# A change to a kernel

A Trainium2 kernel in Tile for eight cores. Each change is traced through the code before it is run; then its result is given, and at the end why.

## The inputs

From the reference program:

~~~python
D_MODEL = 1024
BATCH = 1
SEQ = 256
DEPTH = 1
HEAD_DIM = 64
FOX_HEADS = 6
DIL_CONFIGS = ((128, 1), (512, 4), (2048, 16))
DIL_HEADS_PER_GROUP = 2
DIL_GROUPS = len(DIL_CONFIGS)
DIL_HEADS = DIL_HEADS_PER_GROUP * DIL_GROUPS
MEM_HEADS = 4
MEM_LEN = 256
FOX_W = FOX_HEADS * HEAD_DIM
DIL_W = DIL_HEADS * HEAD_DIM
MEM_W = MEM_HEADS * HEAD_DIM
N_BRANCHES = 3
QBLK = 128
DBLK = 128
T5_BUCKETS = 32
T5_MAX_EXACT = T5_BUCKETS // 2
T5_MAX_DISTANCE = 2048
N_EXPERTS = 32
TOP_K = 4
D_FF_EXPERT = D_MODEL
SWIGLU_LIMIT = 7.0
SWIGLU_ALPHA = 1.702
EBLK = 128
LN_EPS = 1e-5
DEEPNORM_ALPHA = (2 * DEPTH) ** 0.25
DEEPNORM_BETA = (8 * DEPTH) ** -0.25
OFF_FOX_QKV = 0
OFF_FOX_F = OFF_FOX_QKV + 3 * FOX_W
OFF_DIL_QKV = OFF_FOX_F + FOX_HEADS
OFF_MEM_Q = OFF_DIL_QKV + 3 * DIL_W
OFF_GATES = OFF_MEM_Q + MEM_W
D_IN = OFF_GATES + N_BRANCHES * D_MODEL
kernel_name = 'hybrid_fox_dilated_mem_moe_block'
~~~

The reference program's inputs, by name, type and shape, before any split over the cores:

~~~text
x: bfloat16 [1, 256, 1024]
mem: bfloat16 [1, 256, 1024]
w_in: bfloat16 [1, 1024, 5638]
b_fgate: bfloat16 [1, 6]
t5_bias: bfloat16 [32, 6]
w_mem_kv: bfloat16 [1, 1024, 512]
w_br_fox: bfloat16 [1, 384, 1024]
w_br_dil: bfloat16 [1, 384, 1024]
w_br_mem: bfloat16 [1, 256, 1024]
w_out: bfloat16 [1, 1024, 1024]
ln1_g: bfloat16 [1, 1024]
ln1_b: bfloat16 [1, 1024]
w_router: bfloat16 [1, 1024, 32]
b_router: bfloat16 [1, 32]
w_exp_in: bfloat16 [1, 32, 1024, 2048]
b_exp_in: bfloat16 [1, 32, 2048]
w_exp_out: bfloat16 [1, 32, 1024, 1024]
b_exp_out: bfloat16 [1, 32, 1024]
ln2_g: bfloat16 [1, 1024]
ln2_b: bfloat16 [1, 1024]
~~~

## The kernel

This version passes the check below.

~~~python
import math
import numpy as np
import ml_dtypes
from concourse import bass, mybir
BF = mybir.dt.bfloat16
F32 = mybir.dt.float32
ALU = mybir.AluOpType
ACT = mybir.ActivationFunctionType
AX = mybir.AxisListType
GROUPS = [list(range(8))]
NEG = -1.0e30
ALPHA = 2.0 ** 0.25
C = 64
NOV = 192
TAIL = ((0, 512), (512, 256), (768, 256))
AXES = ("core_a", "core_b", "hbm")
def input_shard_spec():
    return {
        "w_br_fox": (None, None, AXES),
        "w_br_dil": (None, None, AXES),
        "w_br_mem": (None, None, AXES),
        "w_out": (None, AXES, None),
        "w_exp_in": (None, AXES, None, None),
        "b_exp_in": (None, AXES, None),
        "w_exp_out": (None, AXES, None, None),
        "b_exp_out": (None, AXES, None),
    }
def _bucket(dist):
    d = np.asarray(dist, dtype=np.int32)
    nf = np.maximum(d, 16).astype(np.float32)
    large = 16 + (np.log(nf / np.float32(16)) / np.float32(math.log(2048 / 16)) * np.float32(16)).astype(np.int32)
    large = np.minimum(large, 31)
    return np.where(d < 16, d, large)
def _bias_tables():
    t = np.zeros((8, 33, 512), np.float32)
    i = np.arange(512)
    d = 255 - i
    for c in range(8):
        if c < 3:
            ok = d >= 0
        elif c < 6:
            dil = (1, 4, 16)[c - 3]
            ok = (d >= 0) & (d % dil == 0) & (d // dil <= 128)
            b = _bucket(np.clip(d, 0, None))
            for k in range(512):
                if ok[k]:
                    t[c, b[k], k] = 1.0
        else:
            ok = np.ones(512, bool)
        t[c, 32] = np.where(ok, 0.0, NEG)
    return t.astype(ml_dtypes.bfloat16)
def _percore():
    f = np.zeros((8, 128, 4), np.float32)
    p = np.arange(128)
    for c in range(8):
        f[c, :, 0] = (p // 16 == c)
        f[c, :, 1] = -1.0 if c < 3 else 0.0
    return f.astype(np.float32)
def kernel(tc, ins, outs):
    nc = tc.nc
    ET = mybir.EngineType
    with tc.manual_schedule(engines={ET.SP, ET.PE}):
        _body(tc, ins, outs)
def _body(tc, ins, outs):
    nc = tc.nc
    ET = mybir.EngineType
    v, s, g, pe, sp = nc.vector, nc.scalar, nc.gpsimd, nc.tensor, nc.sync
    out = outs[0]
    x = ins["x"][0]
    mem = ins["mem"][0]
    w_in = ins["w_in"][0]
    w_mem = ins["w_mem_kv"][0]
    pc_d = nc.inline_tensor(_percore(), name="pc_tab")
    oht_d = nc.inline_tensor(_bias_tables(), name="oht_tab")
    per = tc.alloc_tile_pool(name="per", bufs=1)
    ex0 = tc.alloc_tile_pool(name="ex0", bufs=1)
    att = tc.alloc_tile_pool(name="att", bufs=1)
    psA = tc.alloc_tile_pool(name="psA", bufs=1, space=bass.MemoryType.PSUM)
    drm = tc.alloc_tile_pool(name="drm", bufs=1, space=bass.MemoryType.DRAM)
    def ps(shape, dt=F32, tag="b", bufs=None):
        return psA.tile(shape, dt, tag=tag, bufs={"b": 3, "c": 4, "w": 1}[tag], name=tag)
    big = []
    def bound(i, depth):
        if len(big) >= depth:
            tc.add_manual_dep(i.ins, big[-depth].ins.name,
                              mybir.DependencyInfo(mybir.DependencyClass.Sync, mybir.DependencyReason.DATA),
                              reason="bound the DMA backlog")
        big.append(i)
    def W(val, lo, hi):
        return nc.s_assert_within(val, lo, hi, skip_runtime_bounds_check_because="bounded by core index")
    x_sb = att.tile([128, 2, 1024], BF, name="x_sb")
    srct = att.tile([128, 2, 1024], BF, name="srct")
    xr = x.rearrange("(c p) d -> p c d", p=128)
    mr = mem.rearrange("(c p) d -> p c d", p=128)
    bound(sp.dma_start(out=x_sb[:], in_=xr), 5)
    ones = per.tile([128, 128], BF, name="ones")
    onesb = ones
    v.memset(ones[:], 1.0)
    idt = per.tile([128, 4, 128], BF, name="idt")
    ident, flip, ntri, ustr = (idt[:, i, :] for i in range(4))
    nones = att.tile([128, 128], BF, name="nones")
    v.memset(nones[:], -1.0)
    g.affine_select(ident, ones[:], pattern=[[-1, 128]], compare_op=ALU.is_equal, fill=0.0, base=0, channel_multiplier=1)
    g.affine_select(ntri, nones[:], pattern=[[1, 128]], compare_op=ALU.is_ge, fill=0.0, base=0, channel_multiplier=-1)
    g.affine_select(flip, ones[:], pattern=[[1, 128]], compare_op=ALU.is_equal, fill=0.0, base=-127, channel_multiplier=1)
    iot = per.tile([128, C], BF, name="iot")
    g.iota(iot[:], pattern=[[1, C]], base=1, channel_multiplier=0, allow_small_or_imprecise_dtypes=True)
    iota1 = iot[:]
    pid = sp.partition_id()
    is3 = (pid >= 3)
    is6 = (pid >= 6)
    oht = att.tile([33, 512], BF, name="oht")
    tab = att.tile([33, 2], BF, name="tab")
    pc = att.tile([128, 4], F32, name="pc")
    wf = att.tile([128, 8, 2], BF, name="wf")
    bfg = att.tile([1, 2], BF, name="bfg")
    wq = att.tile([128, 8, 128], BF, name="wq")
    wk = att.tile([128, 8, 128], BF, name="wk")
    wv = att.tile([128, 8, 128], BF, name="wv")
    wg = att.tile([128, 8, 3, 128], BF, name="wg")
    wbr = att.tile([128, 8, 128], BF, name="wbr")
    wo = att.tile([128, 1024], BF, name="wo")
    B = att.tile([128, 2, 384], BF, name="B")
    vec = att.tile([2, 512], BF, name="vec")
    vd = drm.tile([2, 512], BF, name="vd")
    vdap = vd[:]
    br = per.tile([128, 32], BF, name="br")
    b1 = per.tile([128, 2048], BF, name="b1")
    b2 = per.tile([128, 1024], BF, name="b2")
    v.memset(tab[:], 1.0)
    v.memset(oht[:], 0.0)
    v.memset(wf[:], 0.0)
    g.memset(B[:], 0.0)
    g.memset(srct[:], 0.0)
    v.memset(br[:], 0.0)
    v.memset(b1[:], 0.0)
    v.memset(b2[:], 0.0)
    ldum = per.tile([128, 1], F32, name="ldum")
    v.memset(ldum[:], 1.0)
    s.activation(ldum[:], ldum[:], ACT.Softplus)
    qoff = W(sp.snap(pid * 128 + is3 * (1158 - 384) + is6 * (2310 - 1158 - 384)), 0, 2438)
    koff = W(sp.snap(qoff * (1 - is6)), 0, 1414)
    moff = W(sp.snap((pid - 6) * is6 * 128), 0, 128)
    lt6 = sp.snap(1 - is6)
    ge6 = sp.snap(is6 * 1)
    toff = W(sp.snap((pid - 3) * 2 * is3 * (1 - is6)), 0, 4)
    foff = W(sp.snap(1152 + pid * 2 * (1 - is3)), 1152, 1156)
    boff = W(sp.snap(pid * 2 * (1 - is3)), 0, 4)
    def kp(ap):
        return ap.rearrange("(k p) n -> p k n", p=128)
    def after(i, j):
        tc.add_manual_dep(i.ins, j.ins.name, mybir.DependencyInfo(mybir.DependencyClass.Sync, mybir.DependencyReason.DATA),
                          reason="waits for the load of the other branch")
    def on6(dst, sr):
        return sp.dma_start(out=dst, in_=sr, cond=(ge6 != 0))
    def on0(dst, sr, a_):
        b_ = sp.dma_start(out=dst, in_=sr, cond=(lt6 != 0))
        tc.declare_no_dep(b_.ins, a_.ins, reason="one of the two runs")
        bound(b_, 4)
    sp.dma_start(out=tab[0:32, :], in_=ins["t5_bias"][:, bass.ds(toff, 2)])
    sp.dma_start(out=oht[:], in_=oht_d[bass.ds(pid, 1), :, :].rearrange("o p n -> (o p) n"), cond=(lt6 != 0))
    bound(sp.dma_start(out=wq[:], in_=kp(w_in[:, bass.ds(qoff, 128)])), 4)
    sp.dma_start(out=wf[:], in_=kp(w_in[:, bass.ds(foff, 2)]), cond=(lt6 != 0))
    wka = on6(wk[:], kp(w_mem[:, bass.ds(moff, 128)]))
    sp.dma_start(out=bfg[:], in_=ins["b_fgate"][:, bass.ds(boff, 2)])
    on0(wk[:], kp(w_in[:, bass.ds(koff + 384, 128)]), wka)
    sp.dma_start(out=srct[:], in_=mr, cond=(ge6 != 0))
    wva = on6(wv[:], kp(w_mem[:, bass.ds(moff + 256, 128)]))
    sp.dma_start(out=pc[:], in_=pc_d[bass.ds(pid, 1), :, :].rearrange("o p n -> (o p) n"))
    on0(wv[:], kp(w_in[:, bass.ds(koff + 768, 128)]), wva)
    XS = att.tile([128, 2, 8, 256], BF, name="XS")
    xT = XS[:, 0]
    selp = pe.snap(pe.partition_id() >= 6)
    selp = W(selp, 0, 1)
    sTk = [XS[:, bass.ds(selp, 1), k, :].rearrange("p o n -> p (o n)") for k in range(8)]
    def transp(dst, sr):
        for q in range(2):
            p_ = ps([128, 4, 256], BF)
            for kk in range(4):
                for ch in range(2):
                    pe.transpose(p_[:, kk, ch * 128:(ch + 1) * 128], sr[:, ch, (q * 4 + kk) * 128:(q * 4 + kk + 1) * 128], ident)
            if q == 0:
                v.tensor_copy(dst[:, q * 4:q * 4 + 4, :], p_[:])
            else:
                s.copy(dst[:, q * 4:q * 4 + 4, :], p_[:])
    G4T = per.tile([128, 256], BF, name="G4T")
    v.memset(G4T[:], 0.0)
    def warm(n):
        pw = ps([128, 512], tag="w")
        for _ in range(n):
            pe.matmul(pw[:], lhsT=ident, rhs=idt[:].rearrange("p a b -> p (a b)"), start=True, stop=True)
    pt = ps([2, 512], tag="c")
    pe.matmul(pt[:], lhsT=tab[:], rhs=oht[:], start=True, stop=True)
    v.tensor_copy(vec[:], pt[:])
    transp(XS[:, 0], x_sb)
    for b in range(3):
        if b == 0:
            sp.dma_start(out=vd[:], in_=vec[:])
        if b == 2:
            sp.dma_start(out=B[:], in_=bass.AP(vdap.tensor, vdap.offset, [[1, 128], [512, 2], [1, 384]]), cond=(lt6 != 0))
        bound(sp.dma_start(out=wg[:, :, b, :], in_=kp(w_in[:, bass.ds(pid * 128 + 2566 + b * 1024, 128)])), 4)
    for nm_, h0, nh in (("w_br_fox", 0, 3), ("w_br_dil", 3, 3), ("w_br_mem", 6, 2)):
        bound(sp.dma_start(out=wbr[:, h0:h0 + nh, :], in_=ins[nm_][0].rearrange("(h p) n -> p h n", p=128)), 5)
    bound(sp.dma_start(out=wo[:], in_=ins["w_out"][0]), 5)
    lnq = per.tile([4, 4, 256], BF, name="lnq")
    for i, nm_ in enumerate(("ln1_g", "ln1_b", "ln2_g", "ln2_b")):
        g.dma_start(out=lnq[:, i, :], in_=ins[nm_][0].rearrange("(q f) -> q f", q=4))
    wr = per.tile([128, 4, 64], BF, name="wr")
    g.dma_start(out=wr[:], in_=ins["w_router"][0].rearrange("(q p j) n -> p q (j n)", q=4, j=2))
    g.dma_start(out=br[0:1, :], in_=ins["b_router"][:, :])
    g.dma_start(out=b1[0:4, :], in_=ins["b_exp_in"][0])
    g.dma_start(out=b2[0:4, :], in_=ins["b_exp_out"][0])
    w1v = ins["w_exp_in"][0]
    w2v = ins["w_exp_out"][0]
    def load_expert(pool, e):
        w1 = pool.tile([128, 8, 2048], BF, name=f"w1_{e}", tag=f"w1_{e % 3}")
        w2 = pool.tile([128, 8, 1024], BF, name=f"w2_{e}", tag=f"w2_{e % 3}")
        kk = 4 if e == 3 else 2
        dep = 3 if e == 3 else 4
        for nn in (0, 2, 1, 3):
            for k0 in range(0, 8, kk):
                bound(sp.dma_start(out=w1[:, k0:k0 + kk, nn * 512:(nn + 1) * 512],
                                   in_=kp(w1v[e, k0 * 128:(k0 + kk) * 128, nn * 512:(nn + 1) * 512])), dep + 1 if nn == 0 and e in (0, 3) else dep)
        for c0, cw in (TAIL if e == 3 else ((0, 512), (512, 512))):
            kk = 4 if e == 3 else 2
            for k0 in range(0, 8, kk):
                bound(sp.dma_start(out=w2[:, k0:k0 + kk, c0:c0 + cw],
                                   in_=kp(w2v[e, k0 * 128:(k0 + kk) * 128, c0:c0 + cw])), 5 if e == 3 else dep)
        return w1, w2
    Wt = {}
    Wt[0] = load_expert(ex0, 0)
    Wt[1] = load_expert(ex0, 1)
    LG = att.tile([128, 8, 8], F32, name="LG")
    OTA = att.tile([128, 8, 256], BF, name="OTA")
    YR = per.tile([128, 2, 1024], BF, name="YR")
    H = per.tile([128, 2, 1024], BF, name="H")
    GA = per.tile([128, 2, 64], BF, name="GA")
    cctx = tc.collective(replica_groups=GROUPS, shared_outs=[LG[:], OTA[:], YR[:], H[:], GA[:]], sems=12)
    cc = cctx.__enter__()
    S = cc.sems
    def send(i, dst, srct_, **kw):
        return cc.remote_dma_broadcast_einops(dst, srct_, remote_sem=S[i], **kw)
    def xchg(i, dst, srct_, **kw):
        inc = send(i, dst, srct_, **kw)
        cc.wait_inc(S[i], inc, acquire=[dst])
    def hilo(name, p_, scale):
        hi = att.tile([128, 256], BF, name=name + "h")
        lo = att.tile([128, 256], BF, name=name + "l")
        v.tensor_scalar(hi[:], p_[:], scale, None, op0=ALU.mult)
        v.scalar_tensor_tensor(lo[:], in0=p_[:], scalar=scale, in1=hi[:], op0=ALU.mult, op1=ALU.subtract)
        return hi, lo
    p_ = ps([128, 256])
    for k in range(8):
        pe.matmul(p_[:], lhsT=wq[:, k, :], rhs=xT[:, k, :], start=k == 0, stop=k == 7)
    qh, ql = hilo("q", p_, 0.125)
    pf = ps([128, 2, 2])
    for ch in range(2):
        for k in range(8):
            pe.matmul(pf[:, ch, :], lhsT=xT[:, k, ch * 128:(ch + 1) * 128], rhs=wf[:, k, :], start=k == 0, stop=False)
        pe.matmul(pf[:, ch, :], lhsT=ones[0:1, :], rhs=bfg[:], start=False, stop=True)
    transp(XS[:, 1], srct)
    selz = per.tile([128, 240], BF, name="selz")
    selc = att.tile([128, 240], BF, name="selc")
    L32 = per.tile([128, 128], F32, name="L32")
    cls = att.tile([128, 32], F32, name="cls")
    qsel = att.tile([4, 128], BF, name="qsel")
    fa = att.tile([128, 4], F32, name="fa")
    s.activation(fa[:], pf[:].rearrange("p a b -> p (a b)"), ACT.Softplus, scale=-1.0)
    lf = att.tile([128, 4], F32, name="lf")
    v.tensor_scalar(lf[:], fa[:], pc[:, 1:2], None, op0=ALU.mult)
    lfs = att.tile([128, 2, 4], BF, name="lfs")
    lfb = att.tile([128, 8, 128], BF, name="lfb")
    v.tensor_copy(lfs[:, 0, :], lf[:])
    s.copy(lfb[:, 0:4], lfs[:, 0, :].unsqueeze(2).to_broadcast([128, 4, 128]))
    v.tensor_sub(lfs[:, 1, :], lf[:], lfs[:, 0, :])
    v.tensor_copy(lfb[:, 4:8], lfs[:, 1, :].unsqueeze(2).to_broadcast([128, 4, 128]))
    psc = [ps([128, 256], tag="c") for _ in range(4)]
    pk = ps([128, 256])
    for k in range(8):
        mm_ = pe.matmul(pk[:], lhsT=wk[:, k, :], rhs=sTk[k], start=k == 0, stop=k == 7)
        if k == 0:
            after(mm_, wka)
    kh_, kl = hilo("k", pk, 1.0)
    for i in range(2):
        for h in range(2):
            l0, l1 = lfb[:, i * 4 + h, :], lfb[:, i * 4 + 2 + h, :]
            for hf in range(2):
                p_ = psc[h * 2 + hf]
                pe.matmul(p_[:, 0:128], lhsT=l0, rhs=ntri, start=i == 0, stop=False, skip_group_check=True)
                pe.matmul(p_[:, 128:256], lhsT=l0, rhs=nones[:], start=False, stop=False, skip_group_check=True)
                pe.matmul(p_[:, 128:256], lhsT=l1, rhs=ntri, start=False, stop=False, skip_group_check=True)
    st = att.tile([128, 8], F32, name="st")
    stv = st[:].rearrange("p (i two) -> p i two", two=2)
    P32 = att.tile([128, 4, 256], F32, name="P32")
    for h in range(2):
        for hf in range(2):
            pe.matmul(psc[h * 2 + hf][:], lhsT=flip, rhs=B[:, h, 128 - 128 * hf:384 - 128 * hf], start=False, stop=False, skip_group_check=True)
    for hf in range(2):
        qs = slice(hf * 128, (hf + 1) * 128)
        for j, (qq, kk) in enumerate(((ql, kh_), (qh, kl), (qh, kh_))):
            for h in range(2):
                hs = slice(h * 64, (h + 1) * 64)
                pe.matmul(psc[h * 2 + hf][:], lhsT=qq[hs, qs], rhs=kk[hs, :], start=False, stop=j == 2, skip_group_check=True)
    pv = ps([128, 2, 128])
    for ch in range(2):
        for k in range(8):
            mm_ = pe.matmul(pv[:, ch, :], lhsT=sTk[k][:, ch * 128:(ch + 1) * 128], rhs=wv[:, k, :], start=k == 0, stop=k == 7)
            if ch == 0 and k == 0:
                after(mm_, wva)
    vv = att.tile([128, 2, 128], BF, name="vv")
    for i in (0, 2, 1, 3):
        v.reduce_max(stv[:, i, 0:1], psc[i][:], axis=AX.X, negate=True)
        s.activation(P32[:, i, :], psc[i][:], ACT.Exp, bias=stv[:, i, 0:1], accum_out=stv[:, i, 1:2])
    inc0 = send(0, LG[:], st[:], repeat="R p f -> S p R f")
    v.tensor_copy(vv[:], pv[:])
    rden = att.tile([128, 4], F32, name="rden")
    v.reciprocal(rden[:], stv[:, :, 1])
    Pb = att.tile([128, 4, 256], BF, name="Pb")
    for i in range(4):
        if i % 2 == 0:
            v.tensor_scalar(Pb[:, i, :], P32[:, i, :], rden[:, i:i + 1], None, op0=ALU.mult)
        else:
            s.mul(Pb[:, i, :], P32[:, i, :], rden[:, i:i + 1])
    PT = att.tile([128, 2, 2, 256], BF, name="PT")
    oT = att.tile([128, 256], BF, name="oT")
    po = ps([128, 256])
    for h in range(2):
        p_ = ps([128, 2, 256], BF)
        for kc in range(2):
            for hf in range(2):
                pe.transpose(p_[:, kc, hf * 128:(hf + 1) * 128], Pb[:, h * 2 + hf, kc * 128:(kc + 1) * 128], ident)
        if h == 0:
            v.tensor_copy(PT[:, h], p_[:])
        else:
            s.copy(PT[:, h], p_[:])
    for h in range(2):
        for kc in range(2):
            pe.matmul(po[h * 64:(h + 1) * 64, :], lhsT=vv[:, kc, h * 64:(h + 1) * 64], rhs=PT[:, h, kc, :], start=kc == 0, stop=kc == 1)
    v.tensor_copy(oT[:], po[:])
    inc1 = send(1, OTA[:], oT[:], repeat="R p f -> S p R f")
    cc.wait_inc(S[0], inc0, acquire=[LG[:]])
    cc.wait_inc(S[1], inc1, acquire=[OTA[:]])
    LGv = LG[:].rearrange("p r (i two) -> p r i two", two=2)
    M = att.tile([128, 4], F32, name="M")
    v.tensor_tensor(M[:], in0=LGv[:, 3, :, 0], in1=LGv[:, 4, :, 0], op=ALU.min)
    v.tensor_tensor(M[:], in0=M[:], in1=LGv[:, 5, :, 0], op=ALU.min)
    dd = att.tile([128, 3, 4], F32, name="dd")
    v.tensor_sub(dd[:], M[:].unsqueeze(1).to_broadcast([128, 3, 4]), LGv[:, 3:6, :, 0])
    s.activation(dd[:], dd[:], ACT.Exp)
    v.tensor_mul(dd[:], dd[:], LGv[:, 3:6, :, 1])
    v.tensor_add(M[:], dd[:, 0, :], dd[:, 1, :])
    v.tensor_add(M[:], M[:], dd[:, 2, :])
    v.reciprocal(M[:], M[:])
    v.tensor_mul(dd[:], dd[:], M[:].unsqueeze(1).to_broadcast([128, 3, 4]))
    wb = att.tile([128, 3, 2, 2, 64], BF, name="wb")
    ddv = dd[:].rearrange("p g (h c) -> p g c h", h=2)
    for hf in range(2):
        v.tensor_copy(wb[:, :, hf], ddv[:, :, hf, :].unsqueeze(3).to_broadcast([128, 3, 2, 64]))
    gt = att.tile([128, 3, 256], F32, name="gt")
    for b in range(3):
        p_ = ps([128, 256])
        for k in range(8):
            pe.matmul(p_[:], lhsT=wg[:, k, b, :], rhs=xT[:, k, :], start=k == 0, stop=k == 7)
        s.activation(gt[:, b, :], p_[:], ACT.Tanh, scale=0.5)
    WB = [ps([128, 2, 256], tag="c") for _ in range(2)]
    for gi in range(3):
        for hf in range(2):
            pe.matmul(WB[gi // 2][:, gi % 2, hf * 128:(hf + 1) * 128], lhsT=wb[:, gi, hf].rearrange("p h f -> p (h f)"), rhs=ident,
                      start=True, stop=True)
    OTs = att.tile([128, 3, 256], BF, name="OTs")
    for gi in range(3):
        v.tensor_tensor(OTs[:, gi, :], in0=OTA[:, 3 + gi, :], in1=WB[gi // 2][:, gi % 2, :], op=ALU.mult)
    tb = att.tile([128, 3, 256], F32, name="tb")
    for b, (r0, r1) in ((0, (0, 3)), (2, (6, 8)), (1, (3, 6))):
        p_ = ps([128, 256])
        for r_ in range(r0, r1):
            pe.matmul(p_[:], lhsT=wbr[:, r_, :], rhs=OTs[:, r_ - 3, :] if b == 1 else OTA[:, r_, :], start=r_ == r0, stop=r_ == r1 - 1)
        v.scalar_tensor_tensor(tb[:, b, :], in0=gt[:, b, :], scalar=1.0, in1=p_[:], op0=ALU.add, op1=ALU.mult)
    mg = att.tile([128, 256], BF, name="mg")
    v.tensor_add(tb[:, 0, :], tb[:, 0, :], tb[:, 2, :])
    v.tensor_add(mg[:], tb[:, 0, :], tb[:, 1, :])
    yp = att.tile([128, 2, 1024], BF, name="yp", tag="P32")
    for ch in range(2):
        for n in range(2):
            p_ = ps([128, 512])
            pe.matmul(p_[:], lhsT=mg[:, ch * 128:(ch + 1) * 128], rhs=wo[:, n * 512:(n + 1) * 512], start=True, stop=True)
            if n == 0:
                v.tensor_scalar(yp[:, ch, n * 512:(n + 1) * 512], p_[:], 0.5 / ALPHA, None, op0=ALU.mult)
            else:
                s.mul(yp[:, ch, n * 512:(n + 1) * 512], p_[:], 0.5 / ALPHA)
    xchg(2, YR[:], yp[:], rearrange="R (S t) c f -> S (R t) c f", sizes={"t": 16})
    v.scalar_tensor_tensor(ustr, in0=ntri, scalar=-1.0, in1=ident, op0=ALU.mult, op1=ALU.subtract)
    v.memset(selz[:], 0.0)
    v.reduce_sum(cls[:, 0:16], ident.rearrange("p (b t) -> p t b", b=8), axis=AX.X)
    v.tensor_copy(selz[:, 112:128], cls[:, 0:16])
    v.tensor_scalar(selc[:], selz[:], pc[:, 0:1], None, op0=ALU.mult)
    v.reduce_sum(cls[:].rearrange("p (a t) -> p a t", a=2), ident.rearrange("p (a b t) -> p a t b", a=2, b=4), axis=AX.X)
    v.tensor_scalar(L32[:].rearrange("p (a b t) -> p a b t", a=2, b=4),
                    cls[:].rearrange("p (a t) -> p a t", a=2).unsqueeze(2).to_broadcast([128, 2, 4, 16]), 1.0 / 1024.0, None, op0=ALU.mult)
    v.tensor_copy(qsel[:].rearrange("p (a b t) -> p a b t", a=2, b=4),
                  ident[0:4, 0:4].unsqueeze(1).unsqueeze(3).to_broadcast([4, 2, 4, 16]))
    lnp = per.tile([128, 4, 256], BF, name="lnp")
    for i in range(2):
        p_ = ps([128, 2, 256])
        pe.matmul(p_[:], lhsT=qsel[:], rhs=lnq[:, i * 2:i * 2 + 2, :], start=True, stop=True)
        s.copy(lnp[:, i * 2:i * 2 + 2, :], p_[:])
    pr1 = [ps([128, 128], tag="c") for _ in range(2)]
    for j in range(8):
        for z in range(2):
            pe.matmul(pr1[z][:], lhsT=selc[:, 112 - 16 * j:240 - 16 * j], rhs=x_sb[:, j // 4, (j % 4) * 256 + z * 128:(j % 4) * 256 + z * 128 + 128],
                      start=j == 0, stop=False, skip_group_check=True)
    mhalf = per.tile([128, 1], F32, name="mhalf")
    v.memset(mhalf[:], -0.5)
    epsr = per.tile([128, 2], F32, name="epsr")
    v.memset(epsr[:], 0.0)
    v.memset(epsr[:, 1:2], 256.0 * 1e-5 / (ALPHA * ALPHA))
    def ln_stats_start():
        p_ = ps([128, 2], tag="c")
        pe.matmul(p_[:], lhsT=L32[:], rhs=epsr[:], start=True, stop=False, skip_group_check=True)
        return p_
    def layer_norm(i, pr, pst, outt):
        st2 = per.tile([128, 2, 2], F32, name="st2", tag="st2", bufs=2)
        sq = per.tile([128, 2, 128], F32, name="sq", tag="sq")
        mvs = per.tile([128, 2], F32, name="mvs", tag="mvs", bufs=2)
        hpre = per.tile([128, 256], F32, name="hpre", tag="hpre")
        for z in range(2):
            s.activation(sq[:, z], pr[z][:], ACT.Square, accum_out=st2[:, z, 1:2])
            v.reduce_sum(st2[:, 1 - z, 0:1], pr[1 - z][:], axis=AX.X)
        for z in range(2):
            pe.matmul(pst[:], lhsT=L32[:], rhs=st2[:, z], start=False, stop=z == 1, skip_group_check=True)
        mean = per.tile([128, 2], F32, name="mean", tag="mean", bufs=2)
        v.tensor_copy(mean[:], pst[:])
        v.scalar_tensor_tensor(mvs[:, 0:1], in0=mean[:, 0:1], scalar=mean[:, 0:1], in1=mean[:, 1:2], op0=ALU.mult, op1=ALU.subtract, reverse1=True)
        g.tensor_tensor(mvs[:, 1:2], in0=mvs[:, 0:1], in1=mhalf[:], op=ALU.pow)
        for z in range(2):
            zz = slice(z * 128, (z + 1) * 128)
            v.scalar_tensor_tensor(hpre[:, zz], in0=pr[z][:], scalar=mean[:, 0:1], in1=lnp[:, 2 * i, zz], op0=ALU.subtract, op1=ALU.mult)
        v.scalar_tensor_tensor(outt, in0=hpre[:], scalar=mvs[:, 1:2], in1=lnp[:, 2 * i + 1, :], op0=ALU.mult, op1=ALU.add)
        return hpre, mvs[:, 1:2]
    pst1 = ln_stats_start()
    warm(5)
    for j in range(8):
        for z in range(2):
            pe.matmul(pr1[z][:], lhsT=selz[:, 112 - 16 * j:240 - 16 * j], rhs=YR[:, j // 4, (j % 4) * 256 + z * 128:(j % 4) * 256 + z * 128 + 128],
                      start=False, stop=j == 7, skip_group_check=True)
    hp = per.tile([128, 256], BF, name="hp")
    hlo = per.tile([128, 256], BF, name="hlo")
    h32 = per.tile([128, 256], F32, name="h32")
    hpre, rstd = layer_norm(0, pr1, pst1, hp[:])
    inc = 0
    for c in range(2):
        inc += send(3, H[:, c, :], hp[c * 64:(c + 1) * 64, :], repeat="R (q t) f -> S (R t) (q f)", sizes={"t": 16})
    v.scalar_tensor_tensor(h32[:], in0=hpre[:], scalar=rstd, in1=lnp[:, 1, :], op0=ALU.mult, op1=ALU.add)
    v.tensor_sub(hlo[:], h32[:], hp[:])
    pT = [ps([128, 2, 128], BF) for _ in range(2)]
    for i, hh in enumerate((hp, hlo)):
        for j in range(2):
            pe.transpose(pT[i][:, j, :], hh[:, j::2], ident)
    hT = per.tile([128, 4, 128], BF, name="hT")
    for i in range(2):
        for j in range(2):
            o_ = hT[:, i * 2 + j, :].rearrange("p (q c t) -> p q c t", c=2, q=4)
            i_ = pT[i][:, j, :].rearrange("p (c q t) -> p q c t", c=2, q=4)
            if i == 0:
                v.tensor_copy(o_, i_)
            else:
                s.copy(o_, i_)
    pl = ps([32, 32])
    pe.matmul(pl[:], lhsT=ones[:, 0:32], rhs=br[:], start=True, stop=False)
    for i in range(2):
        for k in range(8):
            pe.matmul(pl[:], lhsT=hT[:, i * 2 + k % 2, (k // 2) * 32:(k // 2) * 32 + 32], rhs=wr[:, k // 2, (k % 2) * 32:(k % 2) * 32 + 32], start=False, stop=i == 1 and k == 7)
    m8 = per.tile([32, 8], F32, name="m8")
    v.max(m8[:], pl[:])
    nm1 = per.tile([32, 1], F32, name="nm1")
    v.tensor_scalar(nm1[:], m8[:, 0:1], -1.0, None, op0=ALU.mult)
    ee = per.tile([32, 32], F32, name="ee")
    s.activation(ee[:], pl[:], ACT.Exp, bias=nm1[:])
    sm = per.tile([32, 1], F32, name="sm")
    v.scalar_tensor_tensor(ee[:], in0=pl[:], scalar=m8[:, 3:4], in1=ee[:], op0=ALU.is_ge, op1=ALU.mult, accum_out=sm[:])
    v.reciprocal(sm[:], sm[:])
    gx = per.tile([32, 64], BF, name="gx")
    v.tensor_scalar(gx[:, 0:32], ee[:], sm[:], None, op0=ALU.mult)
    v.scalar_tensor_tensor(gx[:, 32:64], in0=ee[:], scalar=sm[:], in1=gx[:, 0:32], op0=ALU.mult, op1=ALU.subtract)
    cc.wait_inc(S[3], inc, acquire=[H[:]])
    xchg(4, GA[:], gx[:], repeat="R (c t) f -> S (R t) c f", sizes={"c": 2})
    att.release()
    ex2 = tc.alloc_tile_pool(name="ex2", bufs=1, reuse_waits="tile")
    mo = tc.alloc_tile_pool(name="mo", bufs=1, reuse_waits="tile")
    Wt[2] = load_expert(ex2, 2)
    pid_v = v.partition_id()
    G4 = mo.tile([128, 2, 4], F32, name="G4")
    v.tensor_tensor(G4[:], in0=GA[:, :, bass.ds(pid_v * 4, 4)], in1=GA[:, :, bass.ds(pid_v * 4 + 32, 4)], op=ALU.add)
    mk = mo.tile([128, 2, 4], BF, name="mk")
    v.tensor_scalar(mk[:], G4[:], 0.0, None, op0=ALU.is_gt)
    warm(9)
    pp = ps([128, 2, 4])
    pe.matmul(pp[:, 0, :], lhsT=ustr, rhs=mk[:, 0, :], start=True, stop=True)
    pe.matmul(pp[:, 1, :], lhsT=onesb[:], rhs=mk[:, 0, :], start=True, stop=False)
    pe.matmul(pp[:, 1, :], lhsT=ustr, rhs=mk[:, 1, :], start=False, stop=True)
    pcn = ps([128, 4])
    for ch in range(2):
        pe.matmul(pcn[:], lhsT=onesb[:], rhs=mk[:, ch, :], start=ch == 0, stop=ch == 1)
    pm = mo.tile([128, 2, 4], F32, name="pm")
    v.scalar_tensor_tensor(pm[:], in0=pp[:], scalar=1.0, in1=mk[:], op0=ALU.add, op1=ALU.mult)
    D = mo.tile([128, 2, 4, C], BF, name="D")
    GD = mo.tile([128, 2, 4, 2, C], BF, name="GD")
    for e0, ne in ((0, 1), (1, 3)):
        for ch in range(2):
            v.tensor_tensor(D[:, ch, e0:e0 + ne], in0=iota1.unsqueeze(1).to_broadcast([128, ne, C]),
                            in1=pm[:, ch, e0:e0 + ne].unsqueeze(2).to_broadcast([128, ne, C]), op=ALU.is_equal)
    mx = mo.tile([128, 1], F32, name="mx")
    mxi = mo.tile([128, 1], mybir.dt.int32, name="mxi")
    v.reduce_max(mx[:], pcn[:], axis=AX.X)
    v.tensor_copy(mxi[:], mx[:])
    xg = mo.tile([128, 4, 8, C], BF, name="xg")
    for ch in range(2):
        for dup in range(2):
            g.tensor_tensor(GD[:, ch, :, dup, :], in0=D[:, ch], in1=G4[:, ch, :].unsqueeze(2).to_broadcast([128, 4, C]), op=ALU.mult)
    g4b = mo.tile([128, 2, 4], BF, name="g4b")
    v.tensor_copy(g4b[:], G4[:])
    actb = mo.tile([128, 4, 8, C], BF, name="actb")
    Y = mo.tile([128, 4, 1024], BF, name="Y")
    GT = mo.tile([128, 4, 256], BF, name="GT")
    acc = [[None, None], [None, None]]
    yp2 = mo.tile([128, 2, 1024], BF, name="yp2")
    def combine(n, e):
        for ch in range(2):
            pe.matmul(acc[n][ch][:], lhsT=GT[:, e, ch * 128:(ch + 1) * 128], rhs=Y[:, e, n * 512:(n + 1) * 512],
                      start=False, stop=False, skip_group_check=True)
    def gather(e):
        for kq in range(2):
            p_ = ps([128, 4, C])
            for k4 in range(4):
                k = kq * 4 + k4
                for ch in range(2):
                    pe.matmul(p_[:, k4, :], lhsT=H[:, ch, k * 128:(k + 1) * 128], rhs=D[:, ch, e, :], start=ch == 0, stop=ch == 1)
            if kq == 0:
                v.tensor_copy(xg[:, e, 0:4, :], p_[:])
            else:
                s.copy(xg[:, e, 4:8, :], p_[:])
    def overflow():
        W1 = ex2.tile([128, 8, 2048], BF, name="w1_o", tag="w1_2")
        W2 = ex2.tile([128, 8, 1024], BF, name="w2_o", tag="w2_2")
        scr = ex0.tile([128, 8, 2048], BF, name="scr", tag="w1_1")
        flat = scr[:].rearrange("p k n -> p (k n)")
        pos = [0]
        def carve(n, dt=BF):
            w = n * (2 if dt == F32 else 1)
            ap = flat[:, pos[0]:pos[0] + w]
            pos[0] += w
            return ap.bitcast(F32) if dt == F32 else ap
        xo = carve(8 * NOV).rearrange("p (k n) -> p k n", k=8)
        ao = carve(8 * NOV).rearrange("p (k n) -> p k n", k=8)
        Do = carve(2 * NOV).rearrange("p (k n) -> p k n", k=2)
        Go = carve(2 * NOV).rearrange("p (k n) -> p k n", k=2)
        Yo = carve(2048).rearrange("p (k n) -> p k n", k=2)
        GTo = carve(512).rearrange("p (k n) -> p k n", k=2)
        pj = carve(8, F32).rearrange("p (c e) -> p c e", c=2)
        gg, ll, th = carve(NOV, F32), carve(NOV, F32), carve(NOV, F32)
        for e in range(4):
            for k0 in range(0, 8, 2):
                g.dma_start(out=W1[:, k0:k0 + 2, :], in_=kp(w1v[e, k0 * 128:(k0 + 2) * 128, :]))
            for k0 in range(0, 8, 4):
                g.dma_start(out=W2[:, k0:k0 + 4, :], in_=kp(w2v[e, k0 * 128:(k0 + 4) * 128, :]))
            for j in range(NOV // C):
                v.tensor_scalar(pj, pm[:], -float(C * (j + 1)), None, op0=ALU.add)
                for ch in range(2):
                    v.tensor_tensor(Do[:, ch, j * C:(j + 1) * C], in0=iota1, in1=pj[:, ch, e:e + 1].to_broadcast([128, C]), op=ALU.is_equal)
            for ch in range(2):
                v.tensor_tensor(Go[:, ch, :], in0=Do[:, ch, :], in1=G4[:, ch, e:e + 1].to_broadcast([128, NOV]), op=ALU.mult)
            for k in range(8):
                p_ = ps([128, NOV])
                for ch in range(2):
                    pe.matmul(p_[:], lhsT=H[:, ch, k * 128:(k + 1) * 128], rhs=Do[:, ch, :], start=ch == 0, stop=ch == 1)
                v.tensor_copy(xo[:, k, :], p_[:])
            for mc, mw in ((0, 128), (1, NOV - 128)):
                p_ = ps([128, 256], BF)
                for ch in range(2):
                    pe.transpose(p_[0:mw, ch * 128:(ch + 1) * 128], Go[:, ch, mc * 128:mc * 128 + mw], ident)
                v.tensor_copy(GTo[0:mw, mc, :], p_[0:mw, :])
            for m in range(8):
                pgl = [ps([128, NOV]) for _ in range(2)]
                for dst, mm in ((pgl[0], m), (pgl[1], m + 8)):
                    pe.matmul(dst[:], lhsT=b1[:, mm * 128:(mm + 1) * 128], rhs=ident[:, e:e + 1].to_broadcast([128, NOV]), start=True, stop=False)
                    for k in range(8):
                        pe.matmul(dst[:], lhsT=W1[:, k, mm * 128:(mm + 1) * 128], rhs=xo[:, k, :], start=False, stop=k == 7)
                v.tensor_scalar(gg, pgl[0][:], 7.0, 0.5, op0=ALU.min, op1=ALU.mult)
                s.activation(th, gg, ACT.Tanh, scale=1.702)
                v.tensor_scalar(ll, pgl[1][:], 7.0, -7.0, op0=ALU.min, op1=ALU.max)
                v.scalar_tensor_tensor(th, in0=th, scalar=1.0, in1=gg, op0=ALU.add, op1=ALU.mult)
                v.scalar_tensor_tensor(ao[:, m, :], in0=ll, scalar=1.0, in1=th, op0=ALU.add, op1=ALU.mult)
            for mc, mw in ((0, 128), (1, NOV - 128)):
                for n in range(2):
                    py = ps([128, 512])
                    for k in range(8):
                        pe.matmul(py[0:mw, :], lhsT=ao[:, k, mc * 128:mc * 128 + mw], rhs=W2[:, k, n * 512:(n + 1) * 512], start=k == 0, stop=k == 7)
                    v.tensor_copy(Yo[0:mw, mc, n * 512:(n + 1) * 512], py[0:mw, :])
                    for ch in range(2):
                        pe.matmul(acc[n][ch][:], lhsT=GTo[0:mw, mc, ch * 128:(ch + 1) * 128], rhs=Yo[0:mw, mc, n * 512:(n + 1) * 512],
                                  start=False, stop=False, skip_group_check=True)
    def mm1(e, half):
        w1 = Wt[e][0]
        pg = ps([128, 4, C])
        pl_ = ps([128, 4, C])
        for dst, m0 in ((pg, half * 4), (pl_, half * 4 + 8)):
            for mi in range(4):
                mm = m0 + mi
                pe.matmul(dst[:, mi, :], lhsT=b1[:, mm * 128:(mm + 1) * 128], rhs=ident[:, e:e + 1].to_broadcast([128, C]),
                          start=mi == 0, stop=False, skip_group_check=True)
            for kh in range(0, 8, 4):
                for mi in range(4):
                    mm = m0 + mi
                    for k in range(kh, kh + 4):
                        pe.matmul(dst[:, mi, :], lhsT=w1[:, k, mm * 128:(mm + 1) * 128], rhs=xg[:, e, k, :],
                                  start=False, stop=k == 7, skip_group_check=True)
        if e == 3:
            warm(3)
        gg = mo.tile([128, 4 * C], F32, name="gg", tag="gg", bufs=2)
        ll = mo.tile([128, 4 * C], F32, name="ll", tag="ll", bufs=2)
        th = mo.tile([128, 4 * C], F32, name="th", tag="th", bufs=2)
        v.tensor_scalar(gg[:], pg[:].rearrange("p a c -> p (a c)"), 7.0, 0.5, op0=ALU.min, op1=ALU.mult)
        s.activation(th[:], gg[:], ACT.Tanh, scale=1.702)
        v.tensor_scalar(ll[:], pl_[:].rearrange("p a c -> p (a c)"), 7.0, -7.0, op0=ALU.min, op1=ALU.max)
        v.scalar_tensor_tensor(th[:], in0=th[:], scalar=1.0, in1=gg[:], op0=ALU.add, op1=ALU.mult)
        v.scalar_tensor_tensor(actb[:, e, half * 4:half * 4 + 4, :].rearrange("p a c -> p (a c)"), in0=ll[:], scalar=1.0, in1=th[:],
                               op0=ALU.add, op1=ALU.mult)
    def mm2(e):
        w2 = Wt[e][1]
        for n in range(2):
            py = ps([128, 512], tag="w" if n == 0 else "b")
            for k in range(8):
                p0 = (k % 2) * C
                pe.matmul(py[p0:p0 + C, :], lhsT=actb[:, e, k, :], rhs=w2[:, k, n * 512:(n + 1) * 512], start=k < 2, stop=k >= 6,
                          skip_group_check=True)
            if n == 0:
                v.tensor_copy(Y[:, e, n * 512:(n + 1) * 512], py[:])
            else:
                s.copy(Y[:, e, n * 512:(n + 1) * 512], py[:])
    def tail_mm2(ti):
        e, w2 = 3, Wt[3][1]
        c0, cw = TAIL[ti]
        hw = cw // 2
        pys = [ps([128, hw], tag="b" if ti == 1 else "w")[:], ps([128, hw])[:]]
        for k in range(8):
            p0 = (k % 2) * C
            for z in range(2):
                cz = c0 + z * hw
                pe.matmul(pys[z][p0:p0 + C, :], lhsT=actb[:, e, k, :], rhs=w2[:, k, cz:cz + hw],
                          start=k < 2, stop=k >= 6, skip_group_check=True)
        v.tensor_copy(Y[:, e, c0:c0 + hw], pys[0])
        s.copy(Y[:, e, c0 + hw:c0 + cw], pys[1])
    def tail_send(ti):
        e = 3
        c0, cw = TAIL[ti]
        n, o0 = c0 // 512, c0 % 512
        for ch in range(2):
            pe.matmul(acc[n][ch][:, o0:o0 + cw], lhsT=GT[:, e, ch * 128:(ch + 1) * 128], rhs=Y[:, e, c0:c0 + cw],
                      start=False, stop=c0 + cw == (n + 1) * 512, skip_group_check=True)
        v.tensor_scalar(yp2[:, 0, c0:c0 + cw], acc[n][0][:, o0:o0 + cw], 1.0 / ALPHA, None, op0=ALU.mult)
        s.mul(yp2[:, 1, c0:c0 + cw], acc[n][1][:, o0:o0 + cw], 1.0 / ALPHA)
        xchg(5 + ti, YR[:, :, c0:c0 + cw], yp2[:, :, c0:c0 + cw],
             rearrange="R (S t) c f -> S (R t) c f", sizes={"t": 16})
    gather(0)
    mm1(0, 0)
    mm1(0, 1)
    p_ = ps([128, 4, 256], BF)
    for e_ in range(4):
        for ch in range(2):
            pe.transpose(p_[:, e_, ch * 128:(ch + 1) * 128], GD[:, ch, e_].rearrange("p d c -> p (d c)"), ident)
    v.tensor_copy(GT[:, 0:2], p_[:, 0:2])
    s.copy(GT[:, 2:4], p_[:, 2:4])
    p_ = ps([4, 256], BF)
    for ch in range(2):
        pe.transpose(p_[:, ch * 128:(ch + 1) * 128], g4b[:, ch, :], ident)
    v.tensor_copy(G4T[0:4, :], p_[:])
    gather(1)
    for n in range(2):
        for ch in range(2):
            acc[n][ch] = ps([128, 512], tag="c")
            pe.matmul(acc[n][ch][:], lhsT=G4T[:, ch * 128:(ch + 1) * 128], rhs=b2[:, n * 512:(n + 1) * 512],
                      start=True, stop=False, skip_group_check=True)
    for e in (1, 2):
        mm1(e, 0)
        mm2(e - 1)
        mm1(e, 1)
        if e == 2:
            tc.mark_branch_hint_location("ovf", "LikelyTaken", [ET.PE])
        gather(e + 1)
        for n in range(2):
            combine(n, e - 1)
    mm2(2)
    for n in range(2):
        combine(n, 2)
    Wt[3] = load_expert(ex0, 3)
    most = nc.values_load(mxi[0:1, 0:1], engines=[ET.PE, ET.DVE, ET.Activation, ET.Pool], min_val=0, max_val=256,
                          skip_runtime_bounds_check_because="a count of 256 tokens")
    with tc.If(most > C, preferred_fallthrough_block=True, label="ovf"):
        overflow()
    for half in range(2):
        mm1(3, half)
    tail_mm2(0)
    tail_mm2(1)
    tail_send(0)
    tail_mm2(2)
    tail_send(1)
    tail_send(2)
    pr2 = [ps([128, 128]) for _ in range(2)]
    for i, hh in enumerate((hp, hlo)):
        for z in range(2):
            pe.matmul(pr2[z][:], lhsT=ident, rhs=hh[:, z * 128:(z + 1) * 128], start=i == 0, stop=False, skip_group_check=True)
    order = sorted(range(8), key=lambda j: (j % 4, j // 4))
    for i, j in enumerate(order):
        if j == 3:
            warm(3)
        for z in range(2):
            pe.matmul(pr2[z][:], lhsT=selz[:, 112 - 16 * j:240 - 16 * j], rhs=YR[:, j // 4, (j % 4) * 256 + z * 128:(j % 4) * 256 + z * 128 + 128],
                      start=False, stop=i == 7, skip_group_check=True)
    pst2 = ln_stats_start()
    fo = mo.tile([128, 256], BF, name="fo")
    layer_norm(1, pr2, pst2, fo[:])
    incs = []
    for z in range(4):
        c, u = z // 2, z % 2
        incs.append(send(8 + z, H[:, c, u * 512:(u + 1) * 512], fo[c * 64 + u * 32:c * 64 + u * 32 + 32, :],
                         repeat="R (q t) f -> S (R t) (q f)", sizes={"t": 16}))
    for z in range(4):
        c, u = z // 2, z % 2
        cc.wait_inc(S[8 + z], incs[z], acquire=[H[:, c, u * 512:(u + 1) * 512]])
    cctx.__exit__(None, None, None)
    for z in range(4):
        c, u = z // 2, z % 2
        sp.dma_start(out=out[0, c * 128:(c + 1) * 128, u * 512:(u + 1) * 512], in_=H[:, c, u * 512:(u + 1) * 512])
    mo.release()
    ex2.release()
    drm.release()
    psA.release()
    ex0.release()
    per.release()
~~~

## The check

Each version is built for the chip and then run in the instruction-level simulator with its race detector on. The run must end, and the outputs must be finite and agree with the reference within bounds. A version can fail by a data race, a semaphore race, a deadlock, NaN or inf, wrong values, a read of memory that it has not written, or a refusal by the build. The simulator fills memory that was never written with NaN and refuses most reads of bytes that still belong to an earlier tile. Tile gives a tile its slot at its first write; tiles of one tag take their slots in the order in which the code first writes them, while other ready work may be reordered; a deadlock over slots is found when the kernel is built. The race detector takes semaphore waits and drains, with what follows from them, as order. Queue order serves between TensorE's matmuls and transposes, except in the row-tile case below; on another engine it does not order a compute instruction's write after an earlier compute instruction's read, whatever the distance. It also counts as data races, when nothing orders them, two engines on one PSUM bank and 32-partition quadrant, reads included; two matmuls from different row tiles of one tiling mode into one bank and quadrant; and two Pool instructions in which different Q7 cores both read or both write the same 16 partitions, the cores being counted from each operand's start partition. A wait on an engine's compute instruction covers its earlier compute instructions. Most reads of SBUF or PSUM bytes last written under another tensor's name are refused, padding included.

## Change 1, to the kernel above

~~~diff
--- before.py
+++ after.py
@@ -103,6 +103,7 @@
     g.affine_select(ident, ones[:], pattern=[[-1, 128]], compare_op=ALU.is_equal, fill=0.0, base=0, channel_multiplier=1)
     g.affine_select(ntri, nones[:], pattern=[[1, 128]], compare_op=ALU.is_ge, fill=0.0, base=0, channel_multiplier=-1)
     g.affine_select(flip, ones[:], pattern=[[1, 128]], compare_op=ALU.is_equal, fill=0.0, base=-127, channel_multiplier=1)
+    v.scalar_tensor_tensor(ustr, in0=ntri, scalar=-1.0, in1=ident, op0=ALU.mult, op1=ALU.subtract)
     iot = per.tile([128, C], BF, name="iot")
     g.iota(iot[:], pattern=[[1, C]], base=1, channel_multiplier=0, allow_small_or_imprecise_dtypes=True)
     iota1 = iot[:]
@@ -135,6 +136,10 @@
     v.memset(br[:], 0.0)
     v.memset(b1[:], 0.0)
     v.memset(b2[:], 0.0)
+    pid_s = s.partition_id()
+    toff = W(s.snap((pid_s - 3) * 2 * (pid_s >= 3) * (1 - (pid_s >= 6))), 0, 4)
+    s.dma_start(out=tab[0:32, :], in_=ins["t5_bias"][:, bass.ds(toff, 2)])
+    s.dma_start(out=oht[:], in_=oht_d[bass.ds(pid_s, 1), :, :].rearrange("o p n -> (o p) n"))
     ldum = per.tile([128, 1], F32, name="ldum")
     v.memset(ldum[:], 1.0)
     s.activation(ldum[:], ldum[:], ACT.Softplus)
@@ -143,7 +148,6 @@
     moff = W(sp.snap((pid - 6) * is6 * 128), 0, 128)
     lt6 = sp.snap(1 - is6)
     ge6 = sp.snap(is6 * 1)
-    toff = W(sp.snap((pid - 3) * 2 * is3 * (1 - is6)), 0, 4)
     foff = W(sp.snap(1152 + pid * 2 * (1 - is3)), 1152, 1156)
     boff = W(sp.snap(pid * 2 * (1 - is3)), 0, 4)
     def kp(ap):
@@ -157,8 +161,6 @@
         b_ = sp.dma_start(out=dst, in_=sr, cond=(lt6 != 0))
         tc.declare_no_dep(b_.ins, a_.ins, reason="one of the two runs")
         bound(b_, 4)
-    sp.dma_start(out=tab[0:32, :], in_=ins["t5_bias"][:, bass.ds(toff, 2)])
-    sp.dma_start(out=oht[:], in_=oht_d[bass.ds(pid, 1), :, :].rearrange("o p n -> (o p) n"), cond=(lt6 != 0))
     bound(sp.dma_start(out=wq[:], in_=kp(w_in[:, bass.ds(qoff, 128)])), 4)
     sp.dma_start(out=wf[:], in_=kp(w_in[:, bass.ds(foff, 2)]), cond=(lt6 != 0))
     wka = on6(wk[:], kp(w_mem[:, bass.ds(moff, 128)]))
@@ -235,7 +237,7 @@
     YR = per.tile([128, 2, 1024], BF, name="YR")
     H = per.tile([128, 2, 1024], BF, name="H")
     GA = per.tile([128, 2, 64], BF, name="GA")
-    cctx = tc.collective(replica_groups=GROUPS, shared_outs=[LG[:], OTA[:], YR[:], H[:], GA[:]], sems=12)
+    cctx = tc.collective(replica_groups=GROUPS, shared_outs=[LG[:], OTA[:], YR[:], H[:], GA[:]], sems=13)
     cc = cctx.__enter__()
     S = cc.sems
     def send(i, dst, srct_, **kw):
@@ -307,6 +309,7 @@
             mm_ = pe.matmul(pv[:, ch, :], lhsT=sTk[k][:, ch * 128:(ch + 1) * 128], rhs=wv[:, k, :], start=k == 0, stop=k == 7)
             if ch == 0 and k == 0:
                 after(mm_, wva)
+    warm(3)
     vv = att.tile([128, 2, 128], BF, name="vv")
     for i in (0, 2, 1, 3):
         v.reduce_max(stv[:, i, 0:1], psc[i][:], axis=AX.X, negate=True)
@@ -346,7 +349,7 @@
     v.tensor_tensor(M[:], in0=M[:], in1=LGv[:, 5, :, 0], op=ALU.min)
     dd = att.tile([128, 3, 4], F32, name="dd")
     v.tensor_sub(dd[:], M[:].unsqueeze(1).to_broadcast([128, 3, 4]), LGv[:, 3:6, :, 0])
-    s.activation(dd[:], dd[:], ACT.Exp)
+    dexp = s.activation(dd[:], dd[:], ACT.Exp)
     v.tensor_mul(dd[:], dd[:], LGv[:, 3:6, :, 1])
     v.tensor_add(M[:], dd[:, 0, :], dd[:, 1, :])
     v.tensor_add(M[:], M[:], dd[:, 2, :])
@@ -361,15 +364,19 @@
         p_ = ps([128, 256])
         for k in range(8):
             pe.matmul(p_[:], lhsT=wg[:, k, b, :], rhs=xT[:, k, :], start=k == 0, stop=k == 7)
-        s.activation(gt[:, b, :], p_[:], ACT.Tanh, scale=0.5)
+        ga_ = s.activation(gt[:, b, :], p_[:], ACT.Tanh, scale=0.5)
+        if b >= 1:
+            after(ga_, dexp)
     WB = [ps([128, 2, 256], tag="c") for _ in range(2)]
     for gi in range(3):
         for hf in range(2):
             pe.matmul(WB[gi // 2][:, gi % 2, hf * 128:(hf + 1) * 128], lhsT=wb[:, gi, hf].rearrange("p h f -> p (h f)"), rhs=ident,
                       start=True, stop=True)
+    WS = att.tile([128, 3, 256], BF, name="WS")
+    s.copy(WS[:, 0:2], WB[0][:])
+    s.copy(WS[:, 2], WB[1][:, 0])
     OTs = att.tile([128, 3, 256], BF, name="OTs")
-    for gi in range(3):
-        v.tensor_tensor(OTs[:, gi, :], in0=OTA[:, 3 + gi, :], in1=WB[gi // 2][:, gi % 2, :], op=ALU.mult)
+    v.tensor_tensor(OTs[:], in0=OTA[:, 3:6, :], in1=WS[:], op=ALU.mult)
     tb = att.tile([128, 3, 256], F32, name="tb")
     for b, (r0, r1) in ((0, (0, 3)), (2, (6, 8)), (1, (3, 6))):
         p_ = ps([128, 256])
@@ -380,16 +387,17 @@
     v.tensor_add(tb[:, 0, :], tb[:, 0, :], tb[:, 2, :])
     v.tensor_add(mg[:], tb[:, 0, :], tb[:, 1, :])
     yp = att.tile([128, 2, 1024], BF, name="yp", tag="P32")
-    for ch in range(2):
-        for n in range(2):
+    warm(3)
+    for n in range(2):
+        for ch in range(2):
             p_ = ps([128, 512])
             pe.matmul(p_[:], lhsT=mg[:, ch * 128:(ch + 1) * 128], rhs=wo[:, n * 512:(n + 1) * 512], start=True, stop=True)
-            if n == 0:
+            if ch == 0:
                 v.tensor_scalar(yp[:, ch, n * 512:(n + 1) * 512], p_[:], 0.5 / ALPHA, None, op0=ALU.mult)
             else:
                 s.mul(yp[:, ch, n * 512:(n + 1) * 512], p_[:], 0.5 / ALPHA)
-    xchg(2, YR[:], yp[:], rearrange="R (S t) c f -> S (R t) c f", sizes={"t": 16})
-    v.scalar_tensor_tensor(ustr, in0=ntri, scalar=-1.0, in1=ident, op0=ALU.mult, op1=ALU.subtract)
+        xchg((2, 12)[n], YR[:, :, n * 512:(n + 1) * 512], yp[:, :, n * 512:(n + 1) * 512],
+             rearrange="R (S t) c f -> S (R t) c f", sizes={"t": 16})
     v.memset(selz[:], 0.0)
     v.reduce_sum(cls[:, 0:16], ident.rearrange("p (b t) -> p t b", b=8), axis=AX.X)
     v.tensor_copy(selz[:, 112:128], cls[:, 0:16])
@@ -439,10 +447,10 @@
         return hpre, mvs[:, 1:2]
     pst1 = ln_stats_start()
     warm(5)
-    for j in range(8):
+    for j in sorted(range(8), key=lambda j: (j % 4, j // 4)):
         for z in range(2):
             pe.matmul(pr1[z][:], lhsT=selz[:, 112 - 16 * j:240 - 16 * j], rhs=YR[:, j // 4, (j % 4) * 256 + z * 128:(j % 4) * 256 + z * 128 + 128],
-                      start=False, stop=j == 7, skip_group_check=True)
+                      start=False, stop=False, skip_group_check=True)
     hp = per.tile([128, 256], BF, name="hp")
     hlo = per.tile([128, 256], BF, name="hlo")
     h32 = per.tile([128, 256], F32, name="h32")
@@ -452,6 +460,7 @@
         inc += send(3, H[:, c, :], hp[c * 64:(c + 1) * 64, :], repeat="R (q t) f -> S (R t) (q f)", sizes={"t": 16})
     v.scalar_tensor_tensor(h32[:], in0=hpre[:], scalar=rstd, in1=lnp[:, 1, :], op0=ALU.mult, op1=ALU.add)
     v.tensor_sub(hlo[:], h32[:], hp[:])
+    warm(4)
     pT = [ps([128, 2, 128], BF) for _ in range(2)]
     for i, hh in enumerate((hp, hlo)):
         for j in range(2):
@@ -493,7 +502,7 @@
     v.tensor_tensor(G4[:], in0=GA[:, :, bass.ds(pid_v * 4, 4)], in1=GA[:, :, bass.ds(pid_v * 4 + 32, 4)], op=ALU.add)
     mk = mo.tile([128, 2, 4], BF, name="mk")
     v.tensor_scalar(mk[:], G4[:], 0.0, None, op0=ALU.is_gt)
-    warm(9)
+    warm(14)
     pp = ps([128, 2, 4])
     pe.matmul(pp[:, 0, :], lhsT=ustr, rhs=mk[:, 0, :], start=True, stop=True)
     pe.matmul(pp[:, 1, :], lhsT=onesb[:], rhs=mk[:, 0, :], start=True, stop=False)
@@ -637,17 +646,23 @@
                 v.tensor_copy(Y[:, e, n * 512:(n + 1) * 512], py[:])
             else:
                 s.copy(Y[:, e, n * 512:(n + 1) * 512], py[:])
-    def tail_mm2(ti):
+    pyt = {}
+    yps = []
+    def tail_mm2(ti, k0=0, k1=8):
         e, w2 = 3, Wt[3][1]
         c0, cw = TAIL[ti]
         hw = cw // 2
-        pys = [ps([128, hw], tag="b" if ti == 1 else "w")[:], ps([128, hw])[:]]
-        for k in range(8):
+        if k0 == 0:
+            pyt[ti] = [ps([128, hw], tag="b" if ti == 1 else "w")[:], ps([128, hw])[:]]
+        pys = pyt[ti]
+        for k in range(k0, k1):
             p0 = (k % 2) * C
             for z in range(2):
                 cz = c0 + z * hw
                 pe.matmul(pys[z][p0:p0 + C, :], lhsT=actb[:, e, k, :], rhs=w2[:, k, cz:cz + hw],
                           start=k < 2, stop=k >= 6, skip_group_check=True)
+        if k1 < 8:
+            return
         v.tensor_copy(Y[:, e, c0:c0 + hw], pys[0])
         s.copy(Y[:, e, c0 + hw:c0 + cw], pys[1])
     def tail_send(ti):
@@ -655,10 +670,12 @@
         c0, cw = TAIL[ti]
         n, o0 = c0 // 512, c0 % 512
         for ch in range(2):
-            pe.matmul(acc[n][ch][:, o0:o0 + cw], lhsT=GT[:, e, ch * 128:(ch + 1) * 128], rhs=Y[:, e, c0:c0 + cw],
+            m_ = pe.matmul(acc[n][ch][:, o0:o0 + cw], lhsT=GT[:, e, ch * 128:(ch + 1) * 128], rhs=Y[:, e, c0:c0 + cw],
                       start=False, stop=c0 + cw == (n + 1) * 512, skip_group_check=True)
-        v.tensor_scalar(yp2[:, 0, c0:c0 + cw], acc[n][0][:, o0:o0 + cw], 1.0 / ALPHA, None, op0=ALU.mult)
-        s.mul(yp2[:, 1, c0:c0 + cw], acc[n][1][:, o0:o0 + cw], 1.0 / ALPHA)
+            if ti == 2:
+                tc.declare_no_dep(m_.ins, yps[-2 + ch].ins, reason="other columns of the bank")
+        yps.append(v.tensor_scalar(yp2[:, 0, c0:c0 + cw], acc[n][0][:, o0:o0 + cw], 1.0 / ALPHA, None, op0=ALU.mult))
+        yps.append(s.mul(yp2[:, 1, c0:c0 + cw], acc[n][1][:, o0:o0 + cw], 1.0 / ALPHA))
         xchg(5 + ti, YR[:, :, c0:c0 + cw], yp2[:, :, c0:c0 + cw],
              rearrange="R (S t) c f -> S (R t) c f", sizes={"t": 16})
     gather(0)
@@ -702,8 +719,9 @@
     tail_mm2(0)
     tail_mm2(1)
     tail_send(0)
-    tail_mm2(2)
+    tail_mm2(2, 0, 4)
     tail_send(1)
+    tail_mm2(2, 4, 8)
     tail_send(2)
     pr2 = [ps([128, 128]) for _ in range(2)]
     for i, hh in enumerate((hp, hlo)):
@@ -730,7 +748,7 @@
     cctx.__exit__(None, None, None)
     for z in range(4):
         c, u = z // 2, z % 2
-        sp.dma_start(out=out[0, c * 128:(c + 1) * 128, u * 512:(u + 1) * 512], in_=H[:, c, u * 512:(u + 1) * 512])
+        (sp, s)[u].dma_start(out=out[0, c * 128:(c + 1) * 128, u * 512:(u + 1) * 512], in_=H[:, c, u * 512:(u + 1) * 512])
     mo.release()
     ex2.release()
     drm.release()
~~~

### Trace

1. The hunks in order.
   - `ustr` moves up, beside the Pool selects into `idt`.
   - The loads of `tab` and `oht` move from SP to ACT, with `pid_s` and a new `toff`; the `oht` load loses its `cond`.
   - `sems=12` becomes 13.
   - `warm(3)` is added after `pv` (tag "w").
   - `dexp` is named, and the gates b=1,2 get `after(ga_, dexp)`.
   - A new tile `WS` holds copies of the `WB` banks; `OTs` becomes one multiply.
   - `warm(3)` is added before the `yp` loop; that loop is reordered, and `xchg(2)` is split over S[2] and S[12].
   - The `pr1` loop is reordered, with `stop=False`.
   - `warm(4)` is added, and `warm(9)` becomes `warm(14)`.
   - `tail_mm2` takes a k range; `tail_send(2)` drops a dependency on the entries of `yps`.
   - Half of the output DMAs move to ACT.

2. `ustr`: inputs `ntri` and `ident` are both written by the Pool selects above. With `ntri` = -1 for i >= p, the result is 1 for i >= p minus the diagonal, as before. The output is 256 bytes of `idt`, apart from the bytes of `flip`. Is `idt` fully written before the new early `warm(3)`? `warm` reads all four blocks of `idt`, and the move puts the fourth ahead of every `warm`. Without it that read would have met unwritten bytes; with it the access closes.

3. ACT loads. On core 0 `toff` = (-3)*2*0*1 = 0; core 3 gives 0, core 5 gives 4, core 7 gives 4*2*1*0 = 0, so columns stay in 0..5 of the six heads. Without `cond`, cores 6 and 7 load their own table: `ok` is all ones, so row 32 is 0.0 and rows 0–31 are 0, equal to the memset zeros. `v.memset(tab[:], 1.0)` and `v.memset(oht[:], 0.0)` precede in program order, so the DMAs get waits on them, and `pe.matmul(pt[:], ...)` waits on the DMAs. The DMA page of the Trainium skill puts ACT on HWDGE like SP, and no cast is involved. No remaining line uses the old SP `toff`.

4. Semaphores: indices used are 0, 1, 2, 3, 4, 5–7, 8–11 and now 12. Thirteen slots hold 0..12, and each is used for one exchange, so no wait can be met by another exchange's increments.

5. Gates: could `after(ga_, dexp)` close a cycle? `dexp` needs `LG`, which needs `inc0` from each core; that send needs only `st`, produced before any gate. The gate tiles take tag "b" (3 slots), and a slot held until `dexp` blocks only later PE work. Nothing that feeds `dexp` comes later on PE, so there is no cycle.

6. `WS`: `WB[0][:]` is written for gi=0,1 and both hf, thus whole; `WB[1][:, 0]` for gi=2 only, and exactly that half is copied. Each output is a bf16 weight times the identity, so the bf16 copy loses nothing. The ACT reads PSUM and writes SBUF, which is legal; the DVE then has two bf16 SBUF inputs starting at partition 0. Space: `WS` adds 1536 bytes. `ex0` is 98304, `per` about 28700, `att` about 66400 with `WS`: near 193400 against about 212,800 usable, some 19 KiB clear.

7. The `yp` loop: n=0 writes `yp` columns 0:512 for ch 0 (DVE) and ch 1 (ACT), then sends them; n=1 does 512:1024. The send waits on both writers. If the wait for S[2] stands before the send for S[12] on its queue, each core has already sent its first half, so every wait is met. `YR` is not read before. Could a remote tail write to `YR` meet the `pr1` reads? A peer sends its tail only after it has this core's `H` and `GA`, which follow `layer_norm(0, pr1, ...)`, hence all `pr1` matmuls. The split leaves that chain whole.

8. `pr1` order: j = 0,4,1,5 use columns 0:512, then 2,6,3,7 use 512:1024; all eight appear once, with the same `selz` slice per j. Does the missing stop matter? The PSUM page of the Trainium skill says `last_mm` has no observable effect, and `acc[1]` is already read in `tail_send(1)` after `stop=False`. The next tiles of tag "c" open with `start=True` and `skip_group_check=True`. Closed.

9. The `warm` calls write tag "w" from PE alone; no reader is added, and each new tile there starts with `start=True`.

10. `tail_mm2(2, 0, 4)`: allocates one "w" and one "b" of 128 columns. The "w" slot was last used by `tail_mm2(0)` and is freed by `v.tensor_copy(Y...)`. The "b" tiles so far are one from ti=0 and two from ti=1, so the fourth waits on the ti=0 `s.copy`, which needs only past matmuls. k=0 and k=1 start quadrants 0–1 and 2–3 respectively; k=2,3 add. `tail_send(1)` touches only `acc[1]` banks and allocates nothing in PSUM. k=4..7 then add, and the copies follow. The sum is unchanged.

11. The dropped dependency: at ti=2, `yps` holds four entries; `yps[-2]` is the DVE read of `acc[1][0]` columns 0:256 and `yps[-1]` the ACT read of `acc[1][1]`. The matmul writes columns 256:512 of those same banks, and the PSUM page of the Trainium skill says disjoint columns still collide. Does anything else order them? The matmul reads `Y[:, e, c0:c0 + cw]`, columns 768:1024, written by `v.tensor_copy(Y[:, e, c0:c0 + hw], pys[0])` on DVE and `s.copy(...)` on ACT, and both ch matmuls read both halves. So each waits on a DVE and an ACT instruction.

12. Are those copies behind the `yps` reads? The code writes the reads in `tail_send(1)`, ahead of `tail_mm2(2, 4, 8)`. DVE and ACT are not under the manual schedule, so Tile may reorder ready work. PE is manual: the `tail_send(1)` matmuls precede k=4..7, so the reads become ready sooner and come earlier in the code, and the copies need eight later matmuls. A wait on a copy covers the engine's earlier read. The bank is ordered by this route, though it rests on the scheduler keeping the sooner-ready instruction first.

13. Output: u=1 goes out on ACT after `cc.wait_inc(..., acquire=[H...])`, with each H slice acquired and out slices disjoint. The read depends on the acquired tile, whichever queue issues it.

14. No fault is certain. The riskiest access is the `tail_send(2)` matmul into banks still being read by DVE and ACT; it is closed by its `rhs=Y[:, e, c0:c0 + cw]`, whose writers stand behind those reads. The forecast is a pass, with a bank race as the residual.

Verdict before the run: it passes the check (chance of passing: 82 in 100).

### Result

The version passed the check.

## Why change 1 passed

A near version read memory that it had not written, or went out of bounds:

~~~text
concourse.bass_interp.WorkerFailure: Worker process crashed during simulation: 1 (exit code 1), 2 (exit code 1), 3 (exit code 1), 4 (exit code 1), 5 (exit code 1), 6 (exit code 1), 7 (exit code 1), 8 (exit code 1)
Worker 1 raised RuntimeError: Attempt to read data for sbuf tensor idt_115 (id: 9) accessed memory that's partially uninitialized
(The other workers' errors are in this exception's `raised`, and on stderr.)
~~~

From that version to this one:

~~~diff
--- before.py
+++ after.py
@@ -104,4 +104,5 @@
     g.affine_select(ntri, nones[:], pattern=[[1, 128]], compare_op=ALU.is_ge, fill=0.0, base=0, channel_multiplier=-1)
     g.affine_select(flip, ones[:], pattern=[[1, 128]], compare_op=ALU.is_equal, fill=0.0, base=-127, channel_multiplier=1)
+    v.scalar_tensor_tensor(ustr, in0=ntri, scalar=-1.0, in1=ident, op0=ALU.mult, op1=ALU.subtract)
     iot = per.tile([128, C], BF, name="iot")
     g.iota(iot[:], pattern=[[1, C]], base=1, channel_multiplier=0, allow_small_or_imprecise_dtypes=True)
@@ -398,5 +399,4 @@
         xchg((2, 12)[n], YR[:, :, n * 512:(n + 1) * 512], yp[:, :, n * 512:(n + 1) * 512],
              rearrange="R (S t) c f -> S (R t) c f", sizes={"t": 16})
-    v.scalar_tensor_tensor(ustr, in0=ntri, scalar=-1.0, in1=ident, op0=ALU.mult, op1=ALU.subtract)
     v.memset(selz[:], 0.0)
     v.reduce_sum(cls[:, 0:16], ident.rearrange("p (b t) -> p t b", b=8), axis=AX.X)
~~~

The easiest place to break is `idt`, a tile of four blocks: `ident`, `flip`, `ntri`, `ustr`. `warm` reads all of it through `rhs=idt[:].rearrange("p a b -> p (a b)")`. Before the change the first call was `warm(5)`, issued after `ustr` had been written below `xchg(2, ...)`. Change 1 adds `warm(3)` after the `pv` loop and another before the `yp` loop, both ahead of that old place. It also moves `v.scalar_tensor_tensor(ustr, in0=ntri, ...)` up behind the `flip` select, so all four blocks are written before any `warm`.

The near version differs only in where that line stands. With `ustr` left below the exchange, all eight workers crash, and the one error printed, worker 1's, is "sbuf tensor idt_115 ... partially uninitialized": one block of four unwritten. The message names no instruction, but the first line in the code that reads the `ustr` block is the first added `warm(3)`. The deciding rule, that reading unwritten bytes fails, comes from the check and the message.

The second risk is `tc.declare_no_dep(m_.ins, yps[-2 + ch].ins, ...)`. The matmul still reads `Y` columns 768:1024, written by DVE and ACT copies. A wait on those copies covers each engine's earlier `acc[1]` read if the copies come later there; the clean race-detector run fits that.

On a chip. No chip run of this version is shown, and a pass in the simulator leaves that open.

The trace in hindsight. The forecast was right. Step 2 decided it: the moved line fills the fourth block before any `warm`, and it foretold the near version's failure. Two figures of step 6 are off: with 32-byte padding "`per` about 28700" recounts to about 27900, and "`att` about 66400" to about 66800. The three pools give about 193000 against about 212,800, so its margin of about 19 KiB holds. Step 7 left open whether S[2]'s wait stands before the send for S[12]; `cc.wait_inc` executes nothing by default, and that send writes other columns of `YR` than the acquired ones, so the wait does not hold it. Step 12 rested on a guess that the scheduler keeps the `acc[1]` reads ahead of the copies. The run settles that for the built schedule only.

To carry over. When a change adds an earlier call to a helper that reads a whole tile, list every block of the tile and check that each is written before the new first call.
